# Two transformer blocks: recurrent scan, latent attention, gated linear attention, feed-forward

A Trainium2 kernel in Tile, and a series of changes to it. Each change is traced through the code, then its result is given.

The kernel runs two blocks over 1024 tokens: the first mixes an RWKV-style scan with latent attention, the second mixes gated linear attention with a short convolution, and each ends in a feed-forward layer. Large products split every fp32 operand into a hi and a lo float32r part; `seven` further replaces each 2x2 block product by seven products over the operands in `X`. The tensor engine accumulates in PSUM banks, the vector and scalar engines evacuate and transform, GpSimd takes part of the SBUF elementwise work, and DMAs on the sync queue move weights and intermediates such as `d_qk` and `d_mx`. In `gla`, a log decay is summed per 64-token chunk by a scan and exponentiated into factors for `q`, `k` and the state. Tile derives all waits from tile accesses, and the tags in `SLOTS` bound how many tiles are live.

## The inputs

The reference program's inputs, by name, type and shape:

~~~text
x: float32 [1, 1024, 1024]
positions: int32 [1, 1024]
norm_mix_g: float32 [1, 1024]
w_in: float32 [1, 1024, 4448]
b_gate: float32 [1, 2, 1024]
q_a_norm_g: float32 [1, 256]
kv_a_norm_g: float32 [1, 128]
w_uq: float32 [1, 256, 768]
w_ukv: float32 [1, 128, 1024]
qn_norm_g: float32 [1, 64]
qr_norm_g: float32 [1, 32]
kn_norm_g: float32 [1, 64]
kr_norm_g: float32 [1, 32]
shift_mu: float32 [1, 2, 1984]
w0: float32 [1, 2, 512]
w2: float32 [1, 2, 64, 512]
a0: float32 [1, 512]
a2: float32 [1, 64, 512]
g2: float32 [1, 2, 128, 512]
k_k: float32 [1, 512]
k_a: float32 [1, 512]
r_k: float32 [1, 8, 64]
ln_x_g: float32 [1, 512]
ln_x_b: float32 [1, 512]
w_o: float32 [1, 1024, 1024]
w_merge: float32 [1, 1024, 1024]
norm_ffn_g: float32 [1, 1024]
w_ffn_gate: float32 [1, 1024, 2816]
w_ffn_up: float32 [1, 1024, 2816]
ffn_conv_w: float32 [1, 3, 2816]
ffn_conv_b: float32 [1, 2816]
w_ffn_down: float32 [1, 2816, 1024]
norm1_g_2: float32 [1, 1024]
w_in_2: float32 [1, 1024, 3088]
w_gate_up_2: float32 [1, 16, 256]
b_gate_2: float32 [1, 256]
gla_norm_g_2: float32 [1, 128]
conv_w_2: float32 [1, 3, 512]
w_out_2: float32 [1, 1024, 1024]
norm2_g_2: float32 [1, 1024]
w_ffn_gate_2: float32 [1, 1024, 2816]
w_ffn_up_2: float32 [1, 1024, 2816]
w_ffn_down_2: float32 [1, 2816, 1024]
norm_f_g_2: float32 [1024]
~~~

## The kernel

This version passes the check below. Parts that the changes do not touch are left out, as marked.

~~~python
import math
from contextlib import ExitStack
import numpy as np
import concourse.bass as bass
import concourse.tile as tile
from concourse import mybir
from concourse.masks import make_identity
F32 = mybir.dt.float32
F32R = mybir.dt.float32r
I32 = mybir.dt.int32
AF = mybir.ActivationFunctionType
ALU = mybir.AluOpType
AX = mybir.AxisListType
P = 128
T = 1024
D = 1024
KD = D // P
NCH = 16
FH = 2816
NF = FH // P
NORM_EPS = 1e-6
GN_EPS = 64e-5
DEC = math.exp(-0.5)
QSCALE = 1.0 / math.sqrt(96.0)
HALF = (slice(0, 512), slice(512, 1024))
def _wt(w):
    k, c = w.shape
    return np.ascontiguousarray(w.reshape(k // P, P, c // P, P).transpose(2, 1, 0, 3).reshape(c // P, P, k))
def _cols(v):
    return v.reshape(-1, P).T
GN0 = 5
MS = (0, 1, 4, 5, 6, 7, 2, 3)
LNEXP = "natural_log_exp_and_others"
TANH = "exp_and_others"
SILU = "silu_and_others"
ORDER = (1, 2, 6, 5, 3, 7, 4)
GROUPS = [(0, 4), (4, 4), (8, 3)]
def _wd(w):
    t = w.reshape(NF // 2, 2, P, KD, P).transpose(3, 2, 1, 0, 4)
    return np.concatenate([np.ascontiguousarray(t[:, :, :, p0:p0 + n]).reshape(-1) for p0, n in GROUPS])
ROT = np.concatenate([np.arange(16, 32), np.arange(0, 16)])
def layout(inp):
    a = {k: np.asarray(v) for k, v in inp.items()}
    o = {}
    o["xT"] = np.ascontiguousarray(a["x"][0].T.reshape(KD, P, T))
    o["pos"] = np.ascontiguousarray(a["positions"].reshape(1, T))
    w = a["w_in"][0]
    rw = w[:, 416:2400]
    lo = rw[:, 1536:]
    order = [lo[:, 0:128], lo[:, 128:192], lo[:, 128:192], lo[:, 192:320], lo[:, 320:448]]
    for j in range(4):
        for b in range(3):
            order.append(rw[:, b * 512 + j * P: b * 512 + (j + 1) * P])
    gt = w[:, 2400:]
    for j in range(8):
        order += [gt[:, j * P:(j + 1) * P], gt[:, D + j * P: D + (j + 1) * P]]
    rope = w[:, 384:416]
    order += [w[:, :384], rope, rope, rope[:, ROT], rope[:, ROT]]
    o["w_in"] = _wt(np.concatenate(order, 1))
    def mu(v):
        lo = v[1536:]
        parts = [lo[0:128], lo[128:192], lo[128:192], lo[192:320], lo[320:448]]
        for j in range(4):
            for b in range(3):
                parts.append(v[b * 512 + j * P: b * 512 + (j + 1) * P])
        return _cols(np.concatenate(parts))
    qr, kr = a["qr_norm_g"][0], a["kr_norm_g"][0]
    vec = {
        "g_mix": _cols(a["norm_mix_g"][0]), "g_ffn": _cols(a["norm_ffn_g"][0]),
        "g1_2": _cols(a["norm1_g_2"][0]), "g2_2": _cols(a["norm2_g_2"][0]),
        "mup": mu(a["shift_mu"][0, 0]), "mun": mu(a["shift_mu"][0, 1]),
# ... lines 72 to 74 left out
        "qag": _cols(a["q_a_norm_g"][0]), "kvg": _cols(a["kv_a_norm_g"][0]),
        "qg": _cols(np.concatenate([a["qn_norm_g"][0], qr, qr[ROT]])),
        "krg": _cols(np.concatenate([kr, kr, kr[ROT], kr[ROT]])),
        "kng": _cols(np.concatenate([a["kn_norm_g"][0], a["kn_norm_g"][0]])),
        "bg": _cols(np.concatenate([a["b_gate"][0].reshape(2, 8, P)[b, j] for j in range(8) for b in range(2)])),
        "cw0": _cols(a["ffn_conv_w"][0, 0]), "cw1": _cols(a["ffn_conv_w"][0, 1]), "cw2": _cols(a["ffn_conv_w"][0, 2]),
        "cb": _cols(a["ffn_conv_b"][0]),
        "bg2": _cols(a["b_gate_2"][0]), "glag": _cols(a["gla_norm_g_2"][0]),
        "c20": _cols(a["conv_w_2"][0, 0]), "c21": _cols(a["conv_w_2"][0, 1]), "c22": _cols(a["conv_w_2"][0, 2]),
    }
    o["vec"] = np.ascontiguousarray(np.concatenate([vec[n] for n, _ in VEC], 1))
    o["wlo"] = np.ascontiguousarray(np.stack([
        np.concatenate([a["a2"][0], a["w2"][0, 0]], 0), np.concatenate([a["w2"][0, 1], a["w2"][0, 1]], 0),
        a["g2"][0, 0], a["g2"][0, 1]], 1))
    uq = a["w_uq"][0].reshape(256, 8, 96)
    o["w_uq"] = _wt(np.concatenate([uq, uq[:, :, 64:][:, :, ROT]], 2).reshape(256, 1024))
    ukv = a["w_ukv"][0].reshape(128, 8, 128)
    o["w_ukv"] = np.ascontiguousarray(np.concatenate([ukv[:, :, :64].reshape(128, 512), ukv[:, :, 64:].reshape(128, 512)], 1))
    o["w_oa"] = _wt(a["w_o"][0, :512])
    o["w_ob"] = _wt(a["w_o"][0, 512:])
# ... lines 95 to 109 left out
    o["cst"] = np.ascontiguousarray(np.stack([
        np.tile(inv, 8), np.concatenate([one, one, one, sg]), np.concatenate([one, one, sg, sg])], 1).astype(np.float32))
    return o
VEC = [("g_mix", 8), ("g_ffn", 8), ("g1_2", 8), ("g2_2", 8), ("mup", 16), ("mun", 16), ("a0", 4), ("w0f", 4), ("w0b", 4),
# ... lines 114 to 116 left out
class Prog:
    def __init__(self, nc, tc, I, O, stop=None):
        self.nc, self.tc, self.I, self.O, self.stop = nc, tc, I, O, stop
        self.n, self.aset, self.filler, self.tab = 0, None, [], []
    def nm(self, s):
        self.n += 1
        return f"{s}_{self.n}"
    def acts(self, name):
        if self.aset != name:
            self.aset, old = name, self.tab
            self.pre, self.tab = self.nc.scalar.preload_act_table_set(name).ins, []
            for q in old:
                self.after(self.pre, q)
    def after(self, ins, prev):
        self.tc.add_manual_dep(ins, prev.name, mybir.DependencyInfo(mybir.DependencyClass.NoSync, mybir.DependencyReason.DATA), reason="tables")
    def act(self, tables, *a, **k):
        self.acts(tables)
        ins = self.nc.scalar.activation(*a, **k).ins
        self.after(ins, self.pre)
        self.tab.append(ins)
    def t(self, pool, shape, tag, dt=F32, **kw):
        return pool.tile(shape, dt, tag=tag, name=self.nm(tag), **kw)
    def v(self, name, i=0):
        o = self.voff[name] + i
        return self.vec[:, o:o + 1]
    def split(self, hi, lo, src, lo_eng=None):
        nc = self.nc
        nc.scalar.copy(hi, src)
        (lo_eng or nc.gpsimd).tensor_tensor(out=lo, in0=src, in1=hi, op=ALU.subtract)
    def wload(self, ap, n, lo_eng=None):
        raw = self.t(self.wraw, [P, 1024], "wraw")
        hi = self.t(self.wsp, [P, 1024], "whi", F32R)
        lo = self.t(self.wsp, [P, 1024], "wlo", F32R)
        self.nc.sync.dma_start(out=raw[:, :n], in_=ap)
        self.split(hi[:, :n], lo[:, :n], raw[:, :n], lo_eng)
        return hi, lo
    def mm3(self, ps, w, x, k, nk, m=P, halves=(0, 1), wcol=None):
        nc = self.nc
        whi, wlo = w
        xhi, xlo = x
        c = k * m if wcol is None else wcol
        for n, (a, b) in enumerate(((whi, xhi), (whi, xlo), (wlo, xhi))):
            for h in halves:
                nc.tensor.matmul(ps[:m, h * 512:(h + 1) * 512], a[:, c:c + m], b[:, h * 512:(h + 1) * 512],
                                 start=(k == 0 and n == 0), stop=(k == nk - 1 and n == 2))
    def dense(self, ap, xs, w=None):
        w = w or self.wload(ap, len(xs) * P)
        ps = self.t(self.psA, [P, T], "mm")
        for k in range(len(xs)):
            self.mm3(ps, w, xs[k], k, len(xs))
        return ps
    def rstd(self, out, ss, scale, tmp, eps=None):
        nc = self.nc
        self.act(LNEXP, tmp, ss, AF.Ln, bias=(self.eps if eps is None else eps)[:ss.shape[0], :], scale=scale)
        self.act(LNEXP, out, tmp, AF.Exp, scale=-0.5)
    def consts(self, pool):
        nc = self.nc
        self.voff, o = {}, 0
        for n, c in VEC:
            self.voff[n] = o
            o += c
        self.vec = self.t(pool, [P, o], "vec")
        nc.scalar.dma_start(out=self.vec, in_=self.I["vec"])
        self.ident = self.t(pool, [P, P], "ident")
        make_identity(nc, self.ident)
        self.ones = self.t(pool, [P, P], "ones")
        nc.vector.memset(self.ones, 1.0)
        self.bones = self.t(pool, [P, P], "bones")
        nc.vector.memset(self.bones, 0.0)
        nc.vector.memset(self.bones[0:64, 0:64], 1.0)
        nc.vector.memset(self.bones[64:128, 64:128], 1.0)
        self.eps = self.t(pool, [P, 1], "eps")
        nc.vector.memset(self.eps, NORM_EPS)
        self.epsgn = self.t(pool, [P, 1], "epsgn")
        nc.vector.memset(self.epsgn, GN_EPS)
        self.gmask = []
        for d in range(2):
            m = self.t(pool, [P, P], f"gmask{d}")
            nc.vector.memset(m, 1.0)
            for b in range(2):
                for c in range(2):
                    blk = m[b * 64:(b + 1) * 64, c * 64:(c + 1) * 64]
                    sgn = 1 if d == 0 else -1
                    nc.gpsimd.affine_select(out=blk, in_=blk, pattern=[[sgn, 64]], base=-1 if c == 0 else 0,
                                            channel_multiplier=-sgn, compare_op=ALU.is_ge, fill=0.0)
            self.gmask.append(m)
        der = self.t(pool, [P, 16 + 4 * 5 + 16], "der")
        V = lambda n, c: self.vec[:, self.voff[n]:self.voff[n] + c]
        self.c0 = der[:, 0:16]
        nc.vector.tensor_tensor(out=self.c0, in0=V("mup", 16), in1=V("mun", 16), op=ALU.add)
        nc.vector.tensor_scalar(out=self.c0, in0=self.c0, scalar1=-1.0, scalar2=1.0, op0=ALU.mult, op1=ALU.add)
        self.half = {}
        o = 16
        for n in ("a0", "w0f", "w0b", "k_a"):
            self.half[n] = der[:, o:o + 4]
            nc.vector.tensor_scalar_mul(self.half[n], V(n, 4), 0.5)
            o += 4
        self.kb = der[:, o:o + 4]
        nc.vector.tensor_scalar(out=self.kb, in0=self.half["k_a"], scalar1=-1.0, scalar2=1.0, op0=ALU.mult, op1=ALU.add)
        o += 4
        self.bgh = der[:, o:o + 16]
        nc.vector.tensor_scalar_mul(self.bgh, V("bg", 16), 0.5)
        self.wc = self.t(pool, [P, 4, 2, NCH], "wc")
    def prologue(self):
# ... lines 221 to 223 left out
        for k in range(KD):
# ... lines 225 to 239 left out
            if k == 0:
                acc = sq
            else:
                nc.vector.tensor_tensor(out=acc, in0=acc, in1=sq, op=ALU.add)
        tmp = self.t(self.xp, [P, T], "xin")
        for h in range(2):
            ss = self.t(self.psB, [P, 512], "s1")
            nc.tensor.matmul(ss, self.ones, acc[:, HALF[h]], start=True, stop=True)
            self.act(LNEXP, tmp[:, HALF[h]], ss, AF.Ln, bias=self.eps, scale=1.0 / D)
        self.act(LNEXP, self.rb, tmp, AF.Exp, scale=-0.5)
        return xs
    def shifted(self, ps, i, pool, tag):
        nc = self.nc
        u = self.t(self.sc, [P, 1040], "sc")[:, :T]
        nc.vector.tensor_tensor(out=u, in0=ps, in1=self.rb, op=ALU.mult)
        o = self.t(pool, [P, 1040] if tag == "sc" else [P, T], tag)[:, :T]
        nc.scalar.activation(o, u, AF.Copy, scale=self.c0[:, i:i + 1])
        nc.vector.scalar_tensor_tensor(out=o[:, 1:], in0=u[:, :T - 1], scalar=self.v("mup", i), in1=o[:, 1:], op0=ALU.mult, op1=ALU.add)
        nc.vector.scalar_tensor_tensor(out=o[:, :T - 1], in0=u[:, 1:], scalar=self.v("mun", i), in1=o[:, :T - 1], op0=ALU.mult, op1=ALU.add)
        return o
    def scr(self):
        return self.t(self.sc, [P, 1040], "sc")
    def mmf(self, ps, lhsT, rhs):
        for h in range(2):
            self.nc.tensor.matmul(ps[:, h * 512:(h + 1) * 512], lhsT, rhs[:, h * 512:(h + 1) * 512], start=True, stop=True)
    def lora(self, i, xs):
        nc = self.nc
        ps = self.dense(self.I["w_in"][i], xs, self.w0 if i == 0 else None)
        if i < 2:
            o = self.shifted(ps, i, self.r1k, f"lora{i}")
            r = o[64:128] if i == 0 else o
            self.act(SILU, r, r, AF.Tanh)
            if i == 0:
                self.la = o
            else:
                self.lb = o
        else:
            o = self.shifted(ps, i, self.sc, "sc")
            self.act(SILU, o, o, AF.Tanh, scale=0.5)
            nc.gpsimd.tensor_scalar(out=o, in0=o, scalar1=0.5, scalar2=0.5, op0=ALU.mult, op1=ALU.add)
            nc.sync.dma_start(out=self.d_gl[i - 2], in_=o)
    def rwkv_proj(self, j, xs):
        return {b: self.shifted(self.dense(self.I["w_in"][4 + 3 * j + b], xs), 4 + 3 * j + b, self.r1u, f"u{b}") for b in (1, 0, 2)}
    def rwkv_prep(self, j, u):
# ... lines 284 to 286 left out
        th = []
        for d, (w, x, b) in enumerate(((W[64:128, 0, js], self.la[64:128], "w0f"), (W[0:64, 1, js], self.lb[0:64], "w0b"))):
            ps = self.t(self.psA, [P, T], "mm")
            self.mmf(ps, w, x)
# ... lines 291 to 298 left out
        ps = self.t(self.psA, [P, T], "mm")
        self.mmf(ps, W[0:64, 0, js], self.la[0:64])
        at = self.scr()[:, :T]
        self.act(TANH, at, ps, AF.Tanh, bias=self.half["a0"][:, j:j + 1], scale=0.5)
# ... lines 303 to 444 left out
    def fill(self, n):
        for _ in range(n):
            if self.filler:
                self.filler.pop(0)()
# ... lines 449 to 468 left out
    def mla_prep(self, xs, pool):
# ... lines 470 to 479 left out
        nc.vector.memset(tq[0:64], 1.0)
        nc.vector.tensor_scalar(out=tq[0:64], in0=tq[0:64], scalar1=self.v("qg")[0:64], scalar2=None, op0=ALU.mult)
        self.rope_table(tq, 0, 1, self.v("qg"), (64, 96), (96, 128), (s_(), s_()))
        self.rope_table(tk, 0, 2, self.v("krg"), (0, 64), (64, 128), (s_(), s_()))
        nm = self.t(pool, [P, P], "nm")
        nc.vector.memset(nm, 0.0)
# ... lines 486 to 488 left out
        nc.vector.memset(n32, 1.0 / 32)
        def down(i):
            ps = self.dense(I["w_in"][32 + i], xs)
            u = s_()
            nc.vector.tensor_tensor(out=u, in0=ps, in1=self.rb, op=ALU.mult)
            return u
        def ssq(u, lhsT, n, sq=None):
            ps = [self.t(self.psB, [P, 512], "s1") for _ in range(2)]
            for i, x in enumerate(u):
                q = s_() if sq is None else sq
                nc.scalar.activation(q[:n], x[:n], AF.Square)
                for h in range(2):
                    nc.tensor.matmul(ps[h], lhsT, q[:n, h * 512:(h + 1) * 512], start=(i == 0), stop=(i == len(u) - 1))
            return ps
        def norm(out, ps, scale, tmp):
            for h in range(2):
                c = slice(h * 512, (h + 1) * 512)
                self.act(LNEXP, tmp[:, c], ps[h], AF.Ln, bias=self.eps, scale=scale)
            self.act(LNEXP, out, tmp, AF.Exp, scale=-0.5)
        self.fill(4)
        u, us, ur = down(2), [down(0), down(1)], down(3)
        rb = s_()
        norm(rb, ssq([u], self.ones, P), 1.0 / 128, rb)
        nc.vector.scalar_tensor_tensor(out=u, in0=u, scalar=self.v("kvg"), in1=rb, op0=ALU.mult, op1=ALU.mult)
        ckv = (tl("ch0", F32R), tl("cl0", F32R))
        self.split(*ckv, u, nc.vector)
        rb = s_()
        norm(rb, ssq(us, self.ones, P), 1.0 / 256, rb)
        for i in range(2):
            nc.vector.scalar_tensor_tensor(out=us[i], in0=us[i], scalar=self.v("qag", i), in1=rb, op0=ALU.mult, op1=ALU.mult)
        u = ur
        rb = s_()
        norm(rb, ssq([u], n32, 32), 1.0, rb)
        nc.vector.tensor_tensor(out=u, in0=u, in1=tk, op=ALU.mult)
        nc.vector.tensor_tensor(out=u, in0=u, in1=rb, op=ALU.mult)
        nc.scalar.copy(rb[64:128], u[0:64])
        nc.vector.tensor_tensor(out=u[64:128], in0=rb[64:128], in1=u[64:128], op=ALU.add)
        kr = (s_(F32R), s_(F32R))
        self.split(kr[0][64:128], kr[1][64:128], u[64:128])
        for n in range(2):
            nc.sync.dma_start(out=self.d_kr[n], in_=kr[n][64:128].bitcast(F32))
        wkv = (tl("ch1", F32R), tl("cl1", F32R))
        raw = s_()
        nc.sync.dma_start(out=raw, in_=I["w_ukv"])
        self.split(*wkv, raw)
        for i in range(8):
            ps = self.t(self.psB, [P, 512], "s1")
            c = slice(i * P, (i + 1) * P)
            for n, (a, b) in enumerate(((0, 0), (0, 1), (1, 0))):
                nc.tensor.matmul(ps, ckv[a][:, c], wkv[b][:, 512:1024], start=(n == 0), stop=(n == 2))
            vt = s_()
            nc.scalar.copy(vt[:, :512], ps)
            nc.sync.dma_start(out=self.d_vt[i], in_=vt[:, :512])
# ... lines 542 to 584 left out
    def attention(self, pool, p2):
        nc = self.nc
        def turn(places, shape):
            places.append(places.pop(0))
            return self.t(places[-1][0], shape, places[-1][1])
# ... lines 590 to 596 left out
        def scores(h, i):
            if i == 0:
# ... lines 599 to 602 left out
                Q = [self.t(p2, [P, T], f"q{n}", F32R) for n in range(2)]
# ... lines 604 to 609 left out
            Q, K, _ = heads[h]
# ... lines 611 to 663 left out
    def rwkv_scan(self, jj, pool, p2):
# ... lines 665 to 712 left out
        def scaled(d, n, c):
            sw = self.t(pool, [P, 2, P], f"sw{d}")
            nc.gpsimd.tensor_tensor(out=sw, in0=st[d][n], in1=self.wc[:, js, d, c].unsqueeze(2).broadcast_to([P, 2, P]), op=ALU.mult)
            return sw
        blk, nxt = [None, None], [block(0, 0), block(1, 7)]
        for step in range(NCH):
            for d in range(2):
# ... lines 720 to 726 left out
                U = self.t(self.psC, [P, 512], f"c{d}")
# ... lines 728 to 737 left out
                O = U
# ... lines 739 to 793 left out
    SLOTS = {"r": 3, "w": 4, "l": 4, "t": 8, "k": 2, "x": 28}
    def u(self, tag, dt=F32):
        return self.t(self.U[tag], [P, T], tag, dt)
    def bank(self, tag="b"):
        return self.t(self.PB, [P, 512], tag)
    def wparts(self, ap, n):
        raw, hi, lo = self.u("r"), self.u("w", F32R), self.u("w", F32R)
        self.nc.sync.dma_start(out=raw[:, :n], in_=ap)
        self.split(hi[:, :n], lo[:, :n], raw[:, :n])
        return hi, lo
    def dense2(self, aps, xs, order=None):
        nk = len(xs)
        order = order or (range(nk),)
# ... lines 807 to 817 left out
    def both(self, lhsT, rhs):
        ps = [self.bank(), self.bank()]
        for h in range(2):
            self.nc.tensor.matmul(ps[h], lhsT, rhs[:, HALF[h]], start=True, stop=True)
        return ps
    def flip(self, src):
        ps = [self.bank(), self.bank()]
        for i in range(8):
            self.nc.tensor.transpose(ps[i // 4][:, (i % 4) * P:(i % 4 + 1) * P], src[:, i * P:(i + 1) * P], self.ident)
        return ps
    def rsqrt(self, out, ps, scale):
        nc = self.nc
        for h in range(2):
            self.act(LNEXP, out[:, HALF[h]], ps[h], AF.Ln, bias=self.eps, scale=scale)
        self.act(LNEXP, out, out, AF.Exp, scale=-0.5)
    def sigma(self, tag, i):
        g = self.u(tag)
        self.nc.sync.dma_start(out=g, in_=self.d_gate[i])
        self.act(TANH, g, g, AF.Tanh, bias=self.bgh[:, i:i + 1], scale=0.5)
        return g
    def mix(self, other):
# ... lines 839 to 841 left out
        for b, (src, wn) in enumerate(((self.d_oa, "w_oa"), (self.d_ob, "w_ob"))):
# ... lines 843 to 854 left out
            for j in range(KD):
# ... lines 856 to 863 left out
                else:
                    nc.gpsimd.tensor_tensor(out=g, in0=g, in1=t0[j], op=ALU.add)
                    hi, lo = self.u("x", F32R), self.u("x", F32R)
                    nc.scalar.activation(hi, g, AF.Copy, scale=0.5)
                    nc.vector.scalar_tensor_tensor(out=lo, in0=g, scalar=0.5, in1=hi, op0=ALU.mult, op1=ALU.subtract)
                    ms.append((hi, lo))
            for _ in other:
                pass
        return ms
    def squares(self, acc, x, first):
        nc = self.nc
        if first:
            nc.scalar.activation(acc, x, AF.Square)
        else:
            sq = self.u("l")
            nc.scalar.activation(sq, x, AF.Square)
            nc.vector.tensor_tensor(out=acc, in0=acc, in1=sq, op=ALU.add)
    def rbcast(self, acc):
        rb = self.u("k")
        self.rsqrt(rb, self.both(self.ones, acc), 1.0 / D)
        return rb
    def packed(self, tag, src, lo_eng):
        o = self.u(tag, F32R)
        self.split(o[:, HALF[0]], o[:, HALF[1]], src, lo_eng)
        return o
    def operands(self, X, a, b):
        sub = lambda o, a, b: self.nc.vector.tensor_tensor(out=o, in0=a, in1=b, op=ALU.subtract)
        L, R = HALF
        X[1].append(self.packed("x", a[:, L], self.nc.vector))
        X[2].append(self.packed("x", b[:, L], self.nc.vector))
        sub(a[:, L], a[:, R], a[:, L])
        X[5].append(self.packed("x", a[:, L], self.nc.vector))
        sub(a[:, L], b[:, R], a[:, L])
        X[6].append(self.packed("x", a[:, L], self.nc.gpsimd))
    def operands2(self, X, n):
        nc = self.nc
        sub = lambda o, a, b: nc.vector.tensor_tensor(out=o, in0=a, in1=b, op=ALU.subtract)
        L, R = HALF
        for i, (a, b) in enumerate(X["pairs"]):
            if n == 7:
                sub(a[:, R], b[:, R], a[:, R])
            elif n == 4:
                sub(b[:, L], a[:, L], b[:, L])
            x = {3: b[:, R], 7: a[:, R], 4: b[:, L]}[n]
            X[n].append(self.packed("x", x, nc.gpsimd if i % 2 else nc.vector))
    def residual(self, ms, w, src, dst, gname, order):
        nc = self.nc
        acc = self.u("k")
        X = {n: [] for n in (*ORDER, "pairs")}
        for i in range(4):
            js, x, pair = (i, i + 4), [self.u("l"), self.u("l")], []
            for n, j in enumerate(js):
                nc.sync.dma_start(out=x[n], in_=src[j])
            if i == 0:
                got = self.dense2([w[j] for j in js], ms, order)
            for n, j in enumerate(js):
                ps = got[n] if i == 0 else self.dense2([w[j]], ms)[0]
                for h in range(2):
                    nc.vector.tensor_tensor(out=x[n][:, HALF[h]], in0=ps[h], in1=x[n][:, HALF[h]], op=ALU.add)
                nc.sync.dma_start(out=dst[j], in_=x[n])
                g = self.u("t")
                nc.scalar.activation(g, x[n], AF.Copy, scale=self.v(gname, j))
                self.squares(acc, x[n], j == 0)
                pair.append(g)
            self.operands(X, *pair)
            X["pairs"].append(pair)
        return X, self.rbcast(acc)
    def factor(self, n, A):
        tt, sub = self.nc.vector.tensor_tensor, ALU.subtract
        a, b, c, d = A
        if n == 6:
            tt(out=c, in0=c, in1=d, op=ALU.add)
            tt(out=a, in0=c, in1=a, op=sub)
        elif n == 3:
            tt(out=b, in0=b, in1=a, op=sub)
        elif n == 7:
            tt(out=a, in0=d, in1=a, op=sub)
        return {1: a, 2: b, 6: a, 5: c, 3: b, 7: a, 4: d}[n]
    def seven(self, X, wa, wb, first, late="d", extra=(), step=None):
        nc = self.nc
        tt = lambda o, a, b, op: nc.vector.tensor_tensor(out=o, in0=a, in1=b, op=op)
        L, R = HALF
        ra, rb = self.u("r"), self.u("r")
        nc.sync.dma_start(out=ra, in_=wa)
        nc.sync.dma_start(out=rb, in_=wb)
        A, W = (ra[:, L], ra[:, R], rb[:, L], rb[:, R]), {}
        ps, done = {}, set()
        G, V, v = self.u("t"), self.u("t"), self.t(self.U["v"], [P, 512], "v")
        steps = [("p1", (1,), lambda: nc.scalar.copy(v, ps[1])),
                 ("c11", (2, "p1"), lambda: tt(G[:, L], ps[2], v, ALU.add)),
                 ("u2", (6, "c11"), lambda: tt(v, ps[6], v, ALU.add)),
                 ("u4", (5, "u2"), lambda: tt(G[:, R], ps[5], v, ALU.add)),
                 ("c12", (3, "u4"), lambda: tt(G[:, R], ps[3], G[:, R], ALU.add)),
                 ("u3", (7, "u4"), lambda: tt(v, ps[7], v, ALU.add)),
                 ("c22", (5, "u3"), lambda: tt(V[:, R], ps[5], v, ALU.add)),
                 ("c21", (4, "u3"), lambda: tt(V[:, L], v, ps[4], ALU.subtract))]
        steps += [(n, need, lambda go=go: go(G)) for n, need, go in extra]
        plan = [(n, range(4)) for n in ORDER]
        if first:
            plan = [(n, ks) for ks in ((0, 1), (2,), (3,)) for n in ORDER[:4]] + plan[4:]
        for n, ks in plan:
            if ks[0] == 0:
                w = self.packed("w", self.factor(n, A), nc.gpsimd)
                if not X[n]:
                    self.operands2(X, n)
                W[n] = (w, X[n])
                ps[n] = self.bank(late if n in (2, 5, 7) else "d")
            w, x = W[n]
            for k in ks:
                c, d = slice(k * P, (k + 1) * P), slice(512 + k * P, 512 + (k + 1) * P)
                for i, (a, b) in enumerate(((c, L), (c, R), (d, L))):
                    nc.tensor.matmul(ps[n], w[:, a], x[k][:, b], start=(k == 0 and i == 0), stop=(k == 3 and i == 2))
            if ks[-1] == 3:
                done.add(n)
            for name, need, go in steps:
                if name not in done and all(x in done for x in need):
                    go()
                    done.add(name)
# ... lines 982 to 984 left out
    def hidden(self, X, rb, wg, wu, conv):
        nc = self.nc
        tt = lambda e, o, a, b, op: e.tensor_tensor(out=o, in0=a, in1=b, op=op)
        L, R = HALF
        for f in range(NF):
            got = []
            def act(G):
                tt(nc.vector, G, G, rb, ALU.mult)
                s = self.u("t") if conv else G
                if conv:
                    nc.scalar.activation(s, G, AF.Identity, scale=self.v("cw1", f), bias=self.v("cb", f))
                    nc.vector.scalar_tensor_tensor(out=s[:, 1:], in0=G[:, :T - 1], scalar=self.v("cw0", f), in1=s[:, 1:], op0=ALU.mult, op1=ALU.add)
                    nc.vector.scalar_tensor_tensor(out=s[:, :T - 1], in0=G[:, 1:], scalar=self.v("cw2", f), in1=s[:, :T - 1], op0=ALU.mult, op1=ALU.add)
                self.act(SILU, s, s, AF.Silu)
                nc.gpsimd.tensor_tensor(out=s, in0=s, in1=rb, op=ALU.mult)
                got.append(s)
            G, V = self.seven(X, wg[f], wu[f], f == 0, "b", [("act", ("c11", "c12"), act)])
# ... lines 1002 to 1019 left out
    def down(self, src, wd, each):
        nc = self.nc
        tt = lambda e, o, a, b, op: e.tensor_tensor(out=o, in0=a, in1=b, op=op)
        L, R = HALF
        def load(gi, i):
            p0, n = GROUPS[gi]
            got = [[], []]
            for p in range(p0, p0 + n):
                raw = self.u("l")
                m = min(2, 7 - i)
                nc.sync.dma_start(out=raw[:, :m * 512], in_=self.d_m[p, :, i:i + m, :].rearrange("p n t -> p (n t)"))
                for q in range(m):
                    got[q].append(self.packed("x", raw[:, HALF[q]], nc.vector))
            return {ORDER[i + q]: got[q] for q in range(m)}
# ... lines 1034 to 1037 left out
        for gi, (p0, n) in enumerate(GROUPS):
            last, X, nxt = gi == len(GROUPS) - 1, nxt, {}
            e = n * P
            for j in range(4):
# ... lines 1042 to 1045 left out
                A = []
# ... lines 1047 to 1053 left out
                for i, k in enumerate(ORDER):
# ... lines 1055 to 1081 left out
                    else:
                        tt(nc.vector, x1[:, L], x1[:, L], ps, ALU.subtract)
                        if last:
                            each(j + 4, x1)
                    if not last:
                        if j == 2 and i == 0:
                            nxt.update(load(gi + 1, 0))
                        if j == 3 and i in (1, 3, 5):
                            nxt.update(load(gi + 1, i + 1))
            o += KD * P * 2 * e
    def block2(self, X, rb):
        nc, I = self.nc, self.I
        W = I["w_in_2"]
        L, R = HALF
        tt = lambda e, o, a, b, op: e.tensor_tensor(out=o, in0=a, in1=b, op=op)
        cmask = self.t(self.gs, [P, P], "cmask", bufs=1)
        nc.vector.memset(cmask, 0.0)
# ... lines 1099 to 1104 left out
        def step():
            while units and next(units[0], self) is self:
                units.pop(0)
        def proj(i, j, first=False):
            got = self.seven(X, W[i], W[j], first, extra=[("rb", ("c11", "c12"), lambda G: tt(nc.vector, G, G, rb, ALU.mult))], step=step)
            tt(nc.vector, got[1], got[1], rb, ALU.mult)
            return got
        def kept(dst, x):
            nc.sync.dma_start(out=dst, in_=x)
        def ranks():
            w = self.wparts(I["w_a_2"], P)
            parts = [[(k, X[1][k]) for k in range(4)] + [(4 + k, X[2][k]) for k in range(4)],
                     [(k, X[n][k]) for k in range(4) for n in (1, 5)] + [(4 + k, X[3][k]) for k in range(4)]]
            for h, todo in enumerate(parts):
                ps = self.bank("d")
                for n, (k, x) in enumerate(todo):
                    for m, (q, c) in enumerate(((0, L), (0, R), (1, L))):
                        nc.tensor.matmul(ps[:16], w[q][:, k * 16:k * 16 + 16], x[:, c], start=(n == 0 and m == 0),
                                         stop=(n == len(todo) - 1 and m == 2))
                tt(nc.vector, a[:16, HALF[h]], ps[:16], rb[:16, HALF[h]], ALU.mult)
        def silu(i):
            for n, x in enumerate(proj(8 + 2 * i, 9 + 2 * i)):
                e = self.u("t")
                self.act(LNEXP, e, x, AF.Exp, scale=-1.0)
                self.act(LNEXP, e, e, AF.Ln, bias=1.0)
                self.act(LNEXP, e, e, AF.Exp, scale=-1.0)
                tt(nc.vector, x, x, e, ALU.mult)
                kept(self.d_g2[2 * i + n], x)
        def conv(j):
            u, c = proj(16 + j, 20 + j)
            tt(nc.vector, u, u, c, ALU.mult)
            nc.scalar.activation(c, u, AF.Copy, scale=self.v("c22", j))
            nc.vector.scalar_tensor_tensor(out=c[:, 1:], in0=u[:, :T - 1], scalar=self.v("c21", j), in1=c[:, 1:], op0=ALU.mult, op1=ALU.add)
            nc.vector.scalar_tensor_tensor(out=c[:, 2:], in0=u[:, :T - 2], scalar=self.v("c20", j), in1=c[:, 2:], op0=ALU.mult, op1=ALU.add)
            kept(self.d_cv[j], c)
        def gated(i):
            out = []
            for n, b in enumerate(proj(12 + 2 * i, 13 + 2 * i)):
                c = self.u("t")
                nc.sync.dma_start(out=c, in_=self.d_cv[2 * i + n])
                tt(nc.vector, b, b, c, ALU.mult)
                out.append(b)
            return out
        def store(dst, n0, got):
            for n, x in enumerate(got):
                kept(dst[n0 + n], x)
        store(self.d_qk, 0, proj(0, 2, True))
# ... lines 1152 to 1165 left out
        while units:
            step()
        ms = [None] * KD
        for j in MS:
            f = last[j - 2] if j in (2, 3) else self.u("l")
            if j not in (2, 3):
                nc.sync.dma_start(out=f, in_=self.d_mx[j])
            hi, lo = self.u("x", F32R), self.u("x", F32R)
# ... lines 1174 to 1176 left out
    def gla(self, i, hf, a, wgu, cmask):
        nc = self.nc
        H, (L, R) = HALF[hf], HALF
        by = lambda x: x.rearrange("p (c t) -> p c t", t=64)
        qk, vv = self.u("t"), self.u("l")
# ... lines 1182 to 1184 left out
        s = self.u("l")
        la, e = s[:, L], s[:, R]
        ps = self.bank()
        nc.tensor.matmul(ps, wgu[:, i * P:(i + 1) * P], a[:16, H], start=True, stop=True)
        nc.scalar.activation(e, ps, AF.Abs, bias=self.v("bg2", i))
        nc.vector.tensor_scalar(out=la, in0=ps, scalar1=self.v("bg2", i), scalar2=0.0, op0=ALU.add, op1=ALU.min)
        self.act(LNEXP, e, e, AF.Exp, scale=-1.0)
        self.act(LNEXP, e, e, AF.Ln, bias=1.0)
        nc.vector.tensor_tensor(out=la, in0=la, in1=e, op=ALU.subtract)
        yield
        s2 = self.u("l")
        cum, kd = s2[:, L], s2[:, R]
        c3 = by(cum)
        for c in range(8):
            nc.vector.tensor_tensor_scan(out=c3[:, c, :], data0=self.ones[:, 0:64], data1=by(la)[:, c, :], initial=0.0, op0=ALU.mult, op1=ALU.add)
        self.act(LNEXP, e, cum, AF.Exp, scale=1.0 / 16)
        dk = self.t(self.gs, [P, 8], "dec")
        nc.gpsimd.tensor_copy(dk, by(e)[:, :, 63])
        yield
        nc.vector.scalar_tensor_tensor(out=q, in0=q, scalar=0.125, in1=e, op0=ALU.mult, op1=ALU.mult)
        nc.vector.tensor_tensor(out=by(kd), in0=c3[:, :, 63:64].broadcast_to([P, 8, 64]), in1=c3, op=ALU.subtract)
        self.act(LNEXP, kd, kd, AF.Exp, scale=1.0 / 16)
        nc.vector.tensor_tensor(out=kd, in0=k, in1=kd, op=ALU.mult)
        self.act(LNEXP, cum, cum, AF.Exp, scale=-1.0 / 16)
        nc.gpsimd.tensor_tensor(out=k, in0=k, in1=cum, op=ALU.mult)
        yield
        kv, vo = self.u("t"), self.u("t")
        turned = []
        for src, dst in ((kd, kv[:, L]), (vv[:, L], kv[:, R]), (vv[:, R], vo[:, L])):
            ps = self.bank()
            for m in range(4):
                nc.tensor.transpose(ps[:, m * P:(m + 1) * P], src[:, m * P:(m + 1) * P], self.ident)
            nc.scalar.copy(dst, ps)
            turned.append(dst)
            yield
        kst, vtm = turned[0], turned[1:]
        S = self.u("t").rearrange("p (c v) -> p c v", v=P)
# ... lines 1222 to 1240 left out
        for h in range(2):
# ... lines 1242 to 1265 left out
            nc.vector.scalar_tensor_tensor(out=o, in0=o, scalar=self.v("glag"), in1=g[:, L], op0=ALU.mult, op1=ALU.mult)
            nc.vector.tensor_tensor(out=o, in0=o, in1=gg[:, HALF[h]], op=ALU.mult)
            nc.sync.dma_start(out=self.d_mx[4 + 2 * i + h][:, H], in_=o)
            yield
    def back(self, other):
# ... lines 1271 to 1273 left out
        self.hidden(X, rb, I["wg"], I["wu"], True)
        acc, xg = [], {}
        X2 = {n: [] for n in ORDER}
        def operand(j, x):
            nc.sync.dma_start(out=self.d_x2[j], in_=x)
            if not acc:
                acc.append(self.u("k"))
            g = self.u("l") if j == KD - 1 else x
            if g is not x:
                nc.scalar.activation(g, x, AF.Copy, scale=self.v("g1_2", j))
            self.squares(acc[0], x, j == 0)
            if g is x:
                nc.scalar.activation(g, x, AF.Copy, scale=self.v("g1_2", j))
            xg[j] = g
            if j > 3:
                self.operands(X2, xg[j - 4], g)
        self.down(self.d_x1, I["wd"], operand)
        if self.stop == "ffn1":
            nc.sync.dma_start(out=self.O["x"], in_=self.d_x2)
            return
        rb = self.rbcast(acc[0])
        X2["pairs"] = [(xg[j], xg[j + 4]) for j in range(4)]
        ms = self.block2(X2, rb)
        if self.stop == "b2":
            for j in range(KD):
                for n in range(2):
                    nc.sync.dma_start(out=self.O["m"][(j + 4) % 8, n], in_=ms[j][n].bitcast(F32))
            return
        X, rb = self.residual(ms, I["w_out_2"], self.d_x2, self.d_x1, "g2_2", (MS[:4], MS[4:6], MS[6:]))
        self.hidden(X, rb, I["wg_2"], I["wu_2"], False)
        gf = self.t(self.gs, [P, KD], "gf", bufs=1)
        nc.scalar.dma_start(out=gf, in_=I["gfin"])
        out = [self.u("x") for _ in range(KD)]
        acc2 = []
        def turned(j, x):
            for h, ps in enumerate(self.flip(x)):
                for i in range(4):
                    nc.vector.tensor_copy(out[4 * h + i][:, j * P:(j + 1) * P], ps[:, i * P:(i + 1) * P])
        late = []
        def final(j, x):
            if not acc2:
                acc2.append(self.u("k"))
            g = x
            if j == KD - 1:
                g = self.u("l")
                nc.vector.tensor_scalar(out=g, in0=x, scalar1=gf[:, j:j + 1], scalar2=None, op0=ALU.mult)
            self.squares(acc2[0], x, j == 0)
            if g is x:
# ... lines 1322 to 1339 left out
    def body(self):
        nc, tc, I = self.nc, self.tc, self.I
        pool = lambda n, b=1, side=None, **kw: tc.tile_pool(name=n, bufs=b, side=side, reuse_waits="tile", **kw)
        PS = bass.MemoryType.PSUM
        with ExitStack() as ctx:
            dr = ctx.enter_context(tc.tile_pool(name="dr", bufs=1, space=bass.MemoryType.DRAM))
# ... lines 1346 to 1360 left out
            dt("d_g2", [4, P, T])
            dt("d_mx", [KD, P, T])
            for n in ("d_qk", "d_gv", "d_cv"):
                dt(n, [4, P, T])
            dt("d_gl", [2, P, T])
            dt("d_vt", [8, P, 512])
            dt("d_q", [8, 2, P, T])
            dt("d_k", [8, 2, 64, T])
            dt("d_kr", [2, 64, T])
            keep = ctx.enter_context(pool("keep"))
            self.consts(keep)
            A, w1 = ExitStack(), ExitStack()
            self.psA = w1.enter_context(pool("psA1", 2, space=PS))
            fps = w1.enter_context(pool("psF1", 1, space=PS))
            self.psB = w1.enter_context(pool("psB1", 2, space=PS))
            self.hp = A.enter_context(pool("hp"))
            self.wraw = A.enter_context(pool("wraw", 2))
            self.wsp = A.enter_context(pool("wsp", 2))
            with pool("xp", 6) as self.xp:
                xs = self.prologue()
            self.fp = (A.enter_context(pool("fraw", 1)), A.enter_context(pool("fsp", 1)), A.enter_context(pool("fo", 1)), fps)
            C, B = ExitStack(), ExitStack()
# ... lines 1383 to 1394 left out
            NG = 12
# ... lines 1396 to 1448 left out
    def dump(self):
        for n, ap in self.O.items():
            self.nc.sync.dma_start(out=ap, in_=getattr(self, n))
def kernel(**inputs):
    import concourse.bacc as _bacc
    from concourse.bass_utils import run_bass_kernel_spmd
    arrays = layout(inputs)
    nc = _bacc.Bacc("TRN2", target_bir_lowering=False, num_devices=1)
    I = {n: nc.dram_tensor(n, a.shape, mybir.dt.from_np(a.dtype), kind="ExternalInput").ap() for n, a in arrays.items()}
    O = {"out": nc.dram_tensor("out", (T, D), F32, kind="ExternalOutput").ap()}
    with tile.TileContext(nc, schedule_with_timeline_sim=True) as tc:
        Prog(nc, tc, I, O).body()
    r = run_bass_kernel_spmd(nc, [arrays], core_ids=[0])
    return r.results[0]["out"].reshape(1, T, D)
~~~

## The check

Each version is built for the chip and then run in the instruction-level simulator with its race detector on. The run must end, and the outputs must be finite and agree with the reference within bounds. A version can fail by a data race (a PSUM bank conflict among them), a semaphore race, a deadlock, NaN or inf, wrong values, a read of memory that it has not written, or a refusal by the build. The simulator fills memory that was never written with NaN and refuses most reads of bytes that still belong to an earlier tile. Tile gives a tile its slot at its first write; tiles of one tag take their slots in the order in which the code first writes them, while other ready work may be reordered; a deadlock over slots is found when the kernel is built.

## Change 1, to the kernel above

~~~diff
--- before.py
+++ after.py
@@ -1112,16 +1112,22 @@
         def kept(dst, x):
             nc.sync.dma_start(out=dst, in_=x)
         def ranks():
-            w = self.wparts(I["w_a_2"], P)
+            raw, w = self.u("r"), self.u("w", F32R)
+            nc.sync.dma_start(out=raw[:, :P], in_=I["w_a_2"])
+            w3, r3 = w[:, :KD * 48].rearrange("p (k c) -> p k c", c=48), raw[:, :P].rearrange("p (k c) -> p k c", c=16)
+            nc.scalar.copy(w3[:, :, 0:16], r3)
+            nc.vector.tensor_tensor(out=w3[:, :, 32:48], in0=r3, in1=w3[:, :, 0:16], op=ALU.subtract)
+            nc.vector.tensor_tensor(out=w3[:, :, 16:32], in0=r3, in1=r3, op=ALU.subtract)
             parts = [[(k, X[1][k]) for k in range(4)] + [(4 + k, X[2][k]) for k in range(4)],
                      [(k, X[n][k]) for k in range(4) for n in (1, 5)] + [(4 + k, X[3][k]) for k in range(4)]]
             for h, todo in enumerate(parts):
                 ps = self.bank("d")
                 for n, (k, x) in enumerate(todo):
-                    for m, (q, c) in enumerate(((0, L), (0, R), (1, L))):
-                        nc.tensor.matmul(ps[:16], w[q][:, k * 16:k * 16 + 16], x[:, c], start=(n == 0 and m == 0),
-                                         stop=(n == len(todo) - 1 and m == 2))
-                tt(nc.vector, a[:16, HALF[h]], ps[:16], rb[:16, HALF[h]], ALU.mult)
+                    nc.tensor.matmul(ps[:48], w3[:, k, :], x[:, L], start=(n == 0), stop=False)
+                    nc.tensor.matmul(ps[:48], w3[:, k, :], x[:, R], start=False, stop=(n == len(todo) - 1))
+                nc.scalar.copy(a[:16, HALF[h]], ps[32:48])
+                tt(nc.vector, a[:16, HALF[h]], ps[:16], a[:16, HALF[h]], ALU.add)
+            tt(nc.vector, a[:16], a[:16], rb[:16], ALU.mult)
         def silu(i):
             for n, x in enumerate(proj(8 + 2 * i, 9 + 2 * i)):
                 e = self.u("t")
~~~

The change packs the hi part, a zero block and the lo part of `w_a_2` into one 48-column stationary operand in `ranks` and sums two row groups of `ps` afterwards. Two things are to be checked: whether every column of `w3` that a matmul loads is written with its intended part, and whether `a[:16]` receives rows 32 to 47 of `ps` added to rows 0 to 15.

`w3` views the first `KD * 48` = 384 columns of `w` as 8 blocks of 48, and `r3` views the 8 x 16 = 128 columns of `raw` that the DMA fills. The scalar copy writes columns 0 to 15 of every block with the hi part. The first `tensor_tensor` writes columns 32 to 47 with `r3` minus that hi part, and the second writes columns 16 to 31 with `r3` minus itself, which is 0. All 48 columns that `w3[:, k, :]` loads are therefore written, and Tile orders the matmuls after the three writers.

Each `k` is multiplied with `x[:, L]` and `x[:, R]`, the hi and lo halves that `packed` made. Rows 0 to 15 of `ps` sum the hi products and rows 32 to 47 the lo products. Only the first matmul of a half has `start`; the Trainium skill's PSUM page says it clears the bank on the quadrants written, here partitions 0 to 63, so all 48 rows start afresh. `nc.scalar.copy(a[:16, HALF[h]], ps[32:48])` moves the lo rows to partitions 0 to 15 (a shift of partitions, as `nc.scalar.copy(rb[64:128], u[0:64])` makes in `mla_prep`), the next line adds `ps[:16]`, and `rb[:16]` scales the sum once.

Verdict: it passes the check.

Result: the version passed the check.

## Change 2, to the kernel above

~~~diff
--- before.py
+++ after.py
@@ -1197,7 +1197,7 @@
         c3 = by(cum)
         for c in range(8):
             nc.vector.tensor_tensor_scan(out=c3[:, c, :], data0=self.ones[:, 0:64], data1=by(la)[:, c, :], initial=0.0, op0=ALU.mult, op1=ALU.add)
-        self.act(LNEXP, e, cum, AF.Exp, scale=1.0 / 16)
+        self.act(LNEXP, e, cum, AF.Exp)
         dk = self.t(self.gs, [P, 8], "dec")
         nc.gpsimd.tensor_copy(dk, by(e)[:, :, 63])
         yield
~~~

The change drops the `scale=1.0 / 16` argument from the Exp that writes `e` from `cum` in `gla`. Two things are to be checked: whether `cum` still holds the unscaled running sum when its later Exp reads it, and whether `e`, which feeds `q` and `dk`, uses the same exponent scale as the factors in `kd` and `cum`.

`cum` is written by the eight scans through `c3`. The changed Exp reads `cum` and writes `e`, which is `s[:, R]`, another tile. The subtraction for `kd` then reads `c3`, and the next instruction to overwrite it is `self.act(LNEXP, cum, cum, AF.Exp, scale=-1.0 / 16)`. So `cum` still holds the plain running sum c when its later Exp reads it.

`la` is the minimum of x and 0 less ln(1 + exp(-|x|)), a log sigmoid with no 1/16 in it, so c is the unscaled sum. `kd` receives exp((C - c)/16), with C the chunk's last sum, and `k` is multiplied by exp(-c/16). `e` is now exp(c), and `q` is multiplied by it. At one position the factors of `q` and `k` multiply to exp(15c/16), where reciprocal factors give 1. With x = 0, la is -0.693 and c reaches -44.4 at token 63: `e` becomes 5e-20 in place of 0.0625. `dk` copies column 63 of each chunk of `e`, so the chunk decay is exp(C), inconsistent with `kd`. The outputs carry the wrong decay.

Verdict: it gives wrong values.

Result: the version gave wrong values.

~~~text
output 0 (1, 1024, 1024): relative error 1.023e+00 (under 2e-2 is asked for); farthest at (0, 174, 446): 17.19116973876953 for -26.245656967163086
~~~

## Change 3, on top of change 1

~~~diff
--- before.py
+++ after.py
@@ -47,7 +47,8 @@
     w = a["w_in"][0]
     rw = w[:, 416:2400]
     lo = rw[:, 1536:]
-    order = [lo[:, 0:128], lo[:, 128:192], lo[:, 128:192], lo[:, 192:320], lo[:, 320:448]]
+    rope = w[:, 384:416]
+    order = [lo[:, 0:128], lo[:, 128:192], rope, rope[:, ROT], lo[:, 192:320], lo[:, 320:448]]
     for j in range(4):
         for b in range(3):
             order.append(rw[:, b * 512 + j * P: b * 512 + (j + 1) * P])
@@ -59,7 +60,7 @@
     o["w_in"] = _wt(np.concatenate(order, 1))
     def mu(v):
         lo = v[1536:]
-        parts = [lo[0:128], lo[128:192], lo[128:192], lo[192:320], lo[320:448]]
+        parts = [lo[0:128], lo[128:192], np.zeros(64, v.dtype), lo[192:320], lo[320:448]]
         for j in range(4):
             for b in range(3):
                 parts.append(v[b * 512 + j * P: b * 512 + (j + 1) * P])
@@ -267,8 +268,10 @@
         ps = self.dense(self.I["w_in"][i], xs, self.w0 if i == 0 else None)
         if i < 2:
             o = self.shifted(ps, i, self.r1k, f"lora{i}")
-            r = o[64:128] if i == 0 else o
+            r = o[64:128] if i == 0 else o[0:64]
             self.act(SILU, r, r, AF.Tanh)
+            if i == 1:
+                nc.sync.dma_start(out=self.d_kc, in_=o[64:128])
             if i == 0:
                 self.la = o
             else:
@@ -506,7 +509,10 @@
                 self.act(LNEXP, tmp[:, c], ps[h], AF.Ln, bias=self.eps, scale=scale)
             self.act(LNEXP, out, tmp, AF.Exp, scale=-0.5)
         self.fill(4)
-        u, us, ur = down(2), [down(0), down(1)], down(3)
+        u, us = down(2), [down(0), down(1)]
+        ur = s_()
+        for n in range(4):
+            nc.sync.dma_start(out=ur[n * 32:n * 32 + 32], in_=self.d_kc[n // 2 * 32:n // 2 * 32 + 32])
         rb = s_()
         norm(rb, ssq([u], self.ones, P), 1.0 / 128, rb)
         nc.vector.scalar_tensor_tensor(out=u, in0=u, scalar=self.v("kvg"), in1=rb, op0=ALU.mult, op1=ALU.mult)
@@ -1373,6 +1379,7 @@
             dt("d_q", [8, 2, P, T])
             dt("d_k", [8, 2, 64, T])
             dt("d_kr", [2, 64, T])
+            dt("d_kc", [64, T])
             keep = ctx.enter_context(pool("keep"))
             self.consts(keep)
             A, w1 = ExitStack(), ExitStack()
~~~

The change puts the rope columns into the second half of `w_in` tile 1, stores those rows to `d_kc` from `lora`, and loads `ur` from there instead of calling `down(3)`. Two things are to be checked: whether rows 64 to 127 leave `shifted` without mixing or Tanh, and whether the four loads give `ur` the row order that `tk` expects.

`w_in` tile 1 is now 64 columns of `lo`, 32 of `rope` and 32 of `rope[:, ROT]`. In `mu` the matching 64 entries are zeros, so column 1 of `mup` and of `mun` is 0 in rows 64 to 127, and `c0`, one minus their sum, is 1 there. `shifted` forms `u` as `ps` times `self.rb`, copies it with scale 1, and adds neighbours times 0. These rows leave as `u`, the same product that `down` forms. For `i == 1` the Tanh covers only `o[0:64]`, and the store takes `o[64:128]`. `rwkv_prep` reads `self.lb[0:64]`, which keeps its columns and mixing.

`d_kc` holds the plain rope rows in 0 to 31 and the rotated rows in 32 to 63. For n = 0, 1, 2, 3 the source start `n // 2 * 32` is 0, 0, 32, 32, so `ur` becomes plain, plain, rotated, rotated. `krg`, passed to `rope_table` for `tk`, is ordered `kr, kr, kr[ROT], kr[ROT]`, the same way. Store and loads touch one buffer, whose dependency Tile tracks. `ur` holds the rows that the following norm and rotation use.

Verdict: it passes the check.

Result: the version passed the check.

## Change 4, on top of change 3

~~~diff
--- before.py
+++ after.py
@@ -55,12 +55,11 @@
     gt = w[:, 2400:]
     for j in range(8):
         order += [gt[:, j * P:(j + 1) * P], gt[:, D + j * P: D + (j + 1) * P]]
-    rope = w[:, 384:416]
-    order += [w[:, :384], rope, rope, rope[:, ROT], rope[:, ROT]]
+    order += [w[:, :384]]
     o["w_in"] = _wt(np.concatenate(order, 1))
     def mu(v):
         lo = v[1536:]
-        parts = [lo[0:128], lo[128:192], np.zeros(64, v.dtype), lo[192:320], lo[320:448]]
+        parts = [lo[0:128], lo[128:192], lo[128:192], lo[192:320], lo[320:448]]
         for j in range(4):
             for b in range(3):
                 parts.append(v[b * 512 + j * P: b * 512 + (j + 1) * P])
~~~

The change removes the four trailing rope blocks from `w_in` and fills the second half of tile 1 in `mu` with `lo[128:192]` instead of zeros. Two things are to be checked: whether no call still reads `w_in` tile 35, and whether the rope rows that `lora` stores to `d_kc` pass through `shifted` unmixed with neighbouring tokens.

The columns of `w_in` fill 4 tiles, then 12 for the `rw` blocks, 16 for the gates and 3 for `w[:, :384]`, indices 0 to 34. `mla_prep` calls `down(2)`, `down(0)` and `down(1)`, which read tiles 34, 32 and 33, and `ur` is loaded from `d_kc`. None of these calls indexes tile 35.

Rows 64 to 127 of tile 1 are the rope and rotated rope columns, yet `mu` now gives them `lo[128:192]`, the shift coefficients of a low-rank group. Write p and q for those entries in `mup` and `mun`. `c0` is then 1 - p - q, and `shifted` produces (1 - p - q) u[t] + p u[t-1] + q u[t+1] on these rows. In the version it starts from, p = q = 0 and the rows are u[t]. `lora` stores the blended rows to `d_kc`, and `mla_prep` loads them as `ur`. The norm rescales each token and `tk` rotates it for its own position, so neither takes the neighbours out again. `kr`, written to `d_kr`, is the wrong rope key, and attention is computed with it.

Verdict: it gives wrong values.

Result: the version gave wrong values.

~~~text
output 0 (1, 1024, 1024): relative error 1.327e+00 (under 2e-2 is asked for); farthest at (0, 815, 20): -22.50083351135254 for 28.794567108154297
~~~

## Change 5, to the kernel above

~~~diff
--- before.py
+++ after.py
@@ -895,21 +895,22 @@
         X[5].append(self.packed("x", a[:, L], self.nc.vector))
         sub(a[:, L], b[:, R], a[:, L])
         X[6].append(self.packed("x", a[:, L], self.nc.gpsimd))
-    def operands2(self, X, n):
+    def operands2(self, X, xg):
         nc = self.nc
         sub = lambda o, a, b: nc.vector.tensor_tensor(out=o, in0=a, in1=b, op=ALU.subtract)
         L, R = HALF
-        for i, (a, b) in enumerate(X["pairs"]):
-            if n == 7:
-                sub(a[:, R], b[:, R], a[:, R])
-            elif n == 4:
-                sub(b[:, L], a[:, L], b[:, L])
-            x = {3: b[:, R], 7: a[:, R], 4: b[:, L]}[n]
-            X[n].append(self.packed("x", x, nc.gpsimd if i % 2 else nc.vector))
+        for i, (a, b) in enumerate(xg):
+            X[3].append(self.packed("x", b[:, R], nc.gpsimd if i % 2 else nc.vector))
+        for i, (a, b) in enumerate(xg):
+            sub(a[:, R], b[:, R], a[:, R])
+            X[7].append(self.packed("x", a[:, R], nc.gpsimd if i % 2 else nc.vector))
+        for i, (a, b) in enumerate(xg):
+            sub(b[:, L], a[:, L], b[:, L])
+            X[4].append(self.packed("x", b[:, L], nc.gpsimd if i % 2 else nc.vector))
     def residual(self, ms, w, src, dst, gname, order):
         nc = self.nc
         acc = self.u("k")
-        X = {n: [] for n in (*ORDER, "pairs")}
+        xg, X = [], {n: [] for n in ORDER}
         for i in range(4):
             js, x, pair = (i, i + 4), [self.u("l"), self.u("l")], []
             for n, j in enumerate(js):
@@ -926,8 +927,10 @@
                 self.squares(acc, x[n], j == 0)
                 pair.append(g)
             self.operands(X, *pair)
-            X["pairs"].append(pair)
-        return X, self.rbcast(acc)
+            xg.append(pair)
+        rb = self.rbcast(acc)
+        self.operands2(X, xg)
+        return X, rb
     def factor(self, n, A):
         tt, sub = self.nc.vector.tensor_tensor, ALU.subtract
         a, b, c, d = A
@@ -963,10 +966,7 @@
             plan = [(n, ks) for ks in ((0, 1), (2,), (3,)) for n in ORDER[:4]] + plan[4:]
         for n, ks in plan:
             if ks[0] == 0:
-                w = self.packed("w", self.factor(n, A), nc.gpsimd)
-                if not X[n]:
-                    self.operands2(X, n)
-                W[n] = (w, X[n])
+                W[n] = (self.packed("w", self.factor(n, A), nc.gpsimd), X[n])
                 ps[n] = self.bank(late if n in (2, 5, 7) else "d")
             w, x = W[n]
             for k in ks:
@@ -1191,21 +1191,22 @@
         self.act(LNEXP, e, e, AF.Exp, scale=-1.0)
         self.act(LNEXP, e, e, AF.Ln, bias=1.0)
         nc.vector.tensor_tensor(out=la, in0=la, in1=e, op=ALU.subtract)
+        nc.gpsimd.tensor_scalar(out=la, in0=la, scalar1=1.0 / 16, scalar2=None, op0=ALU.mult)
         yield
         s2 = self.u("l")
         cum, kd = s2[:, L], s2[:, R]
         c3 = by(cum)
         for c in range(8):
             nc.vector.tensor_tensor_scan(out=c3[:, c, :], data0=self.ones[:, 0:64], data1=by(la)[:, c, :], initial=0.0, op0=ALU.mult, op1=ALU.add)
-        self.act(LNEXP, e, cum, AF.Exp, scale=1.0 / 16)
+        self.act(LNEXP, e, cum, AF.Exp)
         dk = self.t(self.gs, [P, 8], "dec")
         nc.gpsimd.tensor_copy(dk, by(e)[:, :, 63])
         yield
         nc.vector.scalar_tensor_tensor(out=q, in0=q, scalar=0.125, in1=e, op0=ALU.mult, op1=ALU.mult)
         nc.vector.tensor_tensor(out=by(kd), in0=c3[:, :, 63:64].broadcast_to([P, 8, 64]), in1=c3, op=ALU.subtract)
-        self.act(LNEXP, kd, kd, AF.Exp, scale=1.0 / 16)
+        self.act(LNEXP, kd, kd, AF.Exp)
         nc.vector.tensor_tensor(out=kd, in0=k, in1=kd, op=ALU.mult)
-        self.act(LNEXP, cum, cum, AF.Exp, scale=-1.0 / 16)
+        self.act(LNEXP, cum, cum, AF.Exp, scale=-1.0)
         nc.gpsimd.tensor_tensor(out=k, in0=k, in1=cum, op=ALU.mult)
         yield
         kv, vo = self.u("t"), self.u("t")
@@ -1292,7 +1293,7 @@
             nc.sync.dma_start(out=self.O["x"], in_=self.d_x2)
             return
         rb = self.rbcast(acc[0])
-        X2["pairs"] = [(xg[j], xg[j + 4]) for j in range(4)]
+        self.operands2(X2, [(xg[j], xg[j + 4]) for j in range(4)])
         ms = self.block2(X2, rb)
         if self.stop == "b2":
             for j in range(KD):
~~~

The change builds operands 3, 7 and 4 in one `operands2` call before `seven` runs, and moves the 1/16 factor in `gla` from the three Exps onto `la`. Two things are to be checked: whether the 28 slots of tag `x` can hold all operands at their first writes, and whether `e`, `kd` and `cum` each carry the 1/16 exactly once.

`SLOTS` gives tag `x` 28 slots. In `residual`, `ms` holds 8 hi and 8 lo tiles, 16 slots, and `operands` packs 4 more for each `i`, so the slots are full after `i` = 2. The four of `i` = 3 come after `dense2` for j = 3 and j = 7, the last readers of `ms`, which wait for no `x` tile; the 16 slots then come free. `operands2` adds 4 tiles each for 3, 7 and 4, so with the 16 that `operands` packed the total is 28, exactly the slots. In `back`, `X2` receives the same 16 and 12, and the version before filled the same 28, the 12 from inside `seven`. Its passes keep the order of the in-place halves: `b[:, R]` is packed first, then `a[:, R]` is replaced, then `b[:, L]`.

`la` is multiplied by 1/16 on GpSimd in SBUF after its last subtraction, and the scans read it afterwards; Tile orders the three accesses. `cum` is therefore c/16, with c the plain sum. `e` is exp(c/16), `kd` is exp of the difference of two such sums, and `cum` becomes exp(-c/16) with `scale=-1.0`. Each carries the 1/16 exactly once, as the three scaled Exps did.

Verdict: it passes the check.

Result: the version passed the check.

## Change 6, on top of change 5

~~~diff
--- before.py
+++ after.py
@@ -1198,7 +1198,7 @@
         c3 = by(cum)
         for c in range(8):
             nc.vector.tensor_tensor_scan(out=c3[:, c, :], data0=self.ones[:, 0:64], data1=by(la)[:, c, :], initial=0.0, op0=ALU.mult, op1=ALU.add)
-        self.act(LNEXP, e, cum, AF.Exp)
+        self.act(LNEXP, e, cum, AF.Exp, scale=1.0 / 16)
         dk = self.t(self.gs, [P, 8], "dec")
         nc.gpsimd.tensor_copy(dk, by(e)[:, :, 63])
         yield
~~~

The change adds `scale=1.0 / 16` to the Exp that writes `e` from `cum` in `gla`, where `la` is multiplied by 1/16 before the scan. Two things are to be checked: whether `e` carries the 1/16 factor exactly once, and whether `q` and `dk`, which are built from `e`, match the decay used in `kd` and `cum`.

In the version it starts from, `nc.gpsimd.tensor_scalar(out=la, in0=la, scalar1=1.0 / 16, scalar2=None, op0=ALU.mult)` runs on `la` before the scans read it. With c the sum of the unscaled log decays, `cum` therefore holds c/16. The Trainium skill's page ScalarE: Activation LUTs states that the function is applied to scale times the input plus bias, so the changed Exp computes exp(c/16/16) = exp(c/256). `e` carries the 1/16 twice.

`kd` is built from differences of `c3` with no scale, giving exp((C - c)/16) for the chunk's last sum C, and `cum` becomes exp(-c/16) and multiplies `k`. `q` is multiplied by `e`, so at one position the factors on `q` and `k` multiply to exp(-15c/256), which exceeds 1 for negative c, where they have to cancel. With x = 0, each log decay is -0.693 and C is -44.4: the last column of `e`, which `dk` copies, is 0.841 in place of 0.0625. The chunk decay no longer matches `kd`, and the outputs of `gla` are wrong.

Verdict: it gives wrong values.

Result: the version gave wrong values.

~~~text
output 0 (1, 1024, 1024): relative error 4.612e-01 (under 2e-2 is asked for); farthest at (0, 963, 697): 10.400777816772461 for -18.881454467773438
~~~

## Change 7, on top of change 3

~~~diff
--- before.py
+++ after.py
@@ -55,8 +55,7 @@
     gt = w[:, 2400:]
     for j in range(8):
         order += [gt[:, j * P:(j + 1) * P], gt[:, D + j * P: D + (j + 1) * P]]
-    rope = w[:, 384:416]
-    order += [w[:, :384], rope, rope, rope[:, ROT], rope[:, ROT]]
+    order += [w[:, :384]]
     o["w_in"] = _wt(np.concatenate(order, 1))
     def mu(v):
         lo = v[1536:]
~~~

The change removes the four rope blocks at the end of `w_in` in `layout`, leaving the first 384 columns as its last entries. Two things are to be checked: whether no remaining `dense` call indexes `w_in` tile 35, and whether the tiles that `down(0)`, `down(1)` and `down(2)` read keep their indices and contents.

`w_in` is laid out in 128-column tiles: 4 for the low-rank parts, 12 for the `rw` blocks and 16 for the gates make indices 0 to 31. `w[:, :384]` adds 32, 33 and 34, and the four removed blocks of 32 columns were tile 35. `lora` reads `w_in[i]`, `rwkv_proj` reaches at most 4 + 9 + 2 = 15, and `mla_prep` calls `down(2)`, `down(0)` and `down(1)`, indices 34, 32 and 33. The rope key rows come from `d_kc`, so these calls leave tile 35 unread.

The cut is at the end of `order`, so every tile before it keeps its index and its columns. The total is 35 x 128 = 4480 columns, which `_wt` divides evenly, and `kernel` takes the DRAM shape from the array itself. `rope` is still assigned ahead of the first list, where tile 1 uses it. `mu` keeps its 64 zeros, so rows 64 to 127 of that tile still leave `shifted` as `u`. The arithmetic on the chip reads the same values as in the version it starts from.

Verdict: it passes the check.

Result: the version passed the check.

## Change 8, on top of change 5

~~~diff
--- before.py
+++ after.py
@@ -1204,9 +1204,9 @@
         yield
         nc.vector.scalar_tensor_tensor(out=q, in0=q, scalar=0.125, in1=e, op0=ALU.mult, op1=ALU.mult)
         nc.vector.tensor_tensor(out=by(kd), in0=c3[:, :, 63:64].broadcast_to([P, 8, 64]), in1=c3, op=ALU.subtract)
-        self.act(LNEXP, kd, kd, AF.Exp)
+        self.act(LNEXP, kd, kd, AF.Exp, scale=1.0 / 16)
         nc.vector.tensor_tensor(out=kd, in0=k, in1=kd, op=ALU.mult)
-        self.act(LNEXP, cum, cum, AF.Exp, scale=-1.0)
+        self.act(LNEXP, cum, cum, AF.Exp, scale=-1.0 / 16)
         nc.gpsimd.tensor_tensor(out=k, in0=k, in1=cum, op=ALU.mult)
         yield
         kv, vo = self.u("t"), self.u("t")
~~~

The change adds a 1/16 scale to the Exps that write `kd` and `cum` in `gla`, leaving the Exp of `e` and the multiplication of `la` as they are. Two things are to be checked: whether `kd` and `cum` carry the 1/16 factor exactly once, and whether their decay matches that of `e` in `q` and `dk`.

GpSimd multiplies `la` by 1/16 ahead of the scans, so with c the unscaled sum, `cum` holds c/16, and the subtraction from `c3[:, :, 63:64]` leaves (C - c)/16 in `kd`, where C is the chunk's last sum. The two changed Exps scale these values by 1/16 again. `kd` becomes exp((C - c)/256) and `cum` becomes exp(-c/256): both carry the factor twice.

`e` is written by `self.act(LNEXP, e, cum, AF.Exp)` and is exp(c/16), with the factor once. `q` is multiplied by `e` and `k` by the new `cum`, so at one position their factors multiply to exp(15c/256) and do not cancel. With x = 0, each log decay is -0.693 and c at token 63 is -44.4: the product is 0.074 where it has to be 1. `dk` copies the last column of `e` and decays the state by exp(C/16), while `kd` weights the keys of the same chunk by exp((C - c)/256). State and keys follow different decays, and the outputs of `gla` are wrong.

Verdict: it gives wrong values.

Result: the version gave wrong values.

~~~text
output 0 (1, 1024, 1024): relative error 7.300e-01 (under 2e-2 is asked for); farthest at (0, 485, 278): -20.14969253540039 for 12.139120101928711
~~~

## Change 9, on top of change 5

~~~diff
--- before.py
+++ after.py
@@ -1191,7 +1191,6 @@
         self.act(LNEXP, e, e, AF.Exp, scale=-1.0)
         self.act(LNEXP, e, e, AF.Ln, bias=1.0)
         nc.vector.tensor_tensor(out=la, in0=la, in1=e, op=ALU.subtract)
-        nc.gpsimd.tensor_scalar(out=la, in0=la, scalar1=1.0 / 16, scalar2=None, op0=ALU.mult)
         yield
         s2 = self.u("l")
         cum, kd = s2[:, L], s2[:, R]
~~~

The change removes the gpsimd instruction that multiplies `la` by 1/16 before the scan in `gla`. Two things are to be checked: whether `e`, `kd` and `cum` all use one common exponent scale, and whether that scale still includes the 1/16 that the reference applies to the log decay.

With the multiplication gone, `la` goes into the scans as the log sigmoid that the subtraction leaves: the minimum of x and 0 less ln(1 + exp(-|x|)). `cum` holds its plain running sum c, and C is the sum at token 63 of a chunk. `e` is exp(c), `kd` is exp(C - c) and `cum` becomes exp(-c) through `scale=-1.0`. The three agree on one exponent scale, and the factors on `q` and `k` cancel at one position.

That scale lacks the 1/16. None of the three Exps carries it: the first two have no `scale` and the third has only the sign. In the version it starts from, the removed GpSimd instruction was what supplied it. Each token therefore decays by exp(la) in place of exp(la/16). With x = 0, la is -0.693, so a token keeps 0.5 of the state where 0.958 belongs. Over 64 tokens, `dk` is 5e-20 where 0.0625 belongs, and almost nothing passes from one chunk to the next. The outputs of `gla` are wrong.

Verdict: it gives wrong values.

Result: the version gave wrong values.

~~~text
output 0 (1, 1024, 1024): relative error 9.704e-01 (under 2e-2 is asked for); farthest at (0, 236, 787): -20.700519561767578 for 25.75634002685547
~~~
